# A change to a kernel

A Trainium2 kernel in raw Bass. Each change is traced through the code before it is run; then its result is given, and at the end why.

## The inputs

From the reference program:

~~~python
D_MODEL = 1024
BATCH = 1
SEQ = 256
DEPTH = 2
D_MIX = D_MODEL
DN_HEADS = 4
DN_HEAD_DIM = 128
DN_WIDTH = DN_HEADS * DN_HEAD_DIM
DN_CONV = 4
CHUNK = 64
SC_WIDTH = D_MIX - DN_WIDTH
SC_GROUPS = 4
SC_GROUP_DIM = SC_WIDTH // SC_GROUPS
SC_CONV = 3
D_FF = ((8 * D_MODEL + 3 * 256 - 1) // (3 * 256)) * 256
W_IN_COLS = 4 * DN_WIDTH + 2 * DN_HEADS + 3 * SC_WIDTH
EPS = 1e-6
GRID_W = 64
CTX_LEN = 256
HEAD_DIM = 128
N_HEADS = D_MODEL // HEAD_DIM
N_KV_HEADS = N_HEADS // 4
Q_GROUP = N_HEADS // N_KV_HEADS
Q_BLOCK = 128
ATTN_SCALE = HEAD_DIM ** -0.5
ROPE_THETA = 10000.0
ROPE_PAIRS = HEAD_DIM // 4
CONV_WIDTH = 31
CONV_CH = D_MODEL
POOL_WINDOWS = (2, 4, 8, 16)
POOL_GROUPS = len(POOL_WINDOWS)
POOL_CH = D_MODEL
POOL_GROUP_CH = POOL_CH // POOL_GROUPS
N_BRANCH = 3
D_FF_2 = 2816
FFN_CONV_WIDTH = 3
N_MOD = 6
ATTN_W = N_HEADS * HEAD_DIM
KV_W = N_KV_HEADS * HEAD_DIM
Q_END = ATTN_W
K_END = Q_END + KV_W
V_END = K_END + KV_W
CONV_END = V_END + 2 * CONV_CH
def setup_inputs(seed=0):
    out = dict(first_inputs(seed))
    for name, value in second_inputs(seed + 1).items():
        if name != "x":
            out[name + "_2"] = value
    return out
def setup_inputs(seed=0):
    import zlib
    import numpy as np
    out = dict(_drawn_inputs(seed))
    spreads = {}
    factors = {'dn_norm_g': 5.152,
     'sc_norm_g': 3.256,
     'norm2_g': 3.066,
     'final_norm_g': 2.856,
     'ctx_2': 8.0,
     'c_ctx_2': 4.547,
     'b_ada_2': 5.207,
     'b_in_2': 8.0,
     'q_gain_2': 8.0,
     'k_gain_2': 8.0,
     'conv_dw_b_2': 8.0,
     'conv_ln_g_2': 61.652,
     'conv_ln_b_2': 64.0,
     'conv_pw_b_2': 45.429,
     'pool_scale_2': 7.33,
     'b_out_2': 32.426,
     'ffn_dw_b_2': 23.899}
    for name, (base, spread) in spreads.items():
        noise = np.random.default_rng([zlib.crc32(name.encode()), seed]).standard_normal(out[name].shape)
        drawn = base * np.exp(spread * noise) if base else spread * noise
        out[name] = jnp.asarray(drawn.astype(out[name].dtype))
    for name, factor in factors.items():
        out[name] = (out[name] * factor).astype(out[name].dtype)
    return out
~~~

## The kernel

This version passes the check below. Parts that the changes do not touch are left out, as marked.

~~~python
from contextlib import ExitStack
import concourse.bass as bass
from concourse import mybir
import numpy as np
F32 = mybir.dt.float32
ALU = mybir.AluOpType
ACT = mybir.ActivationFunctionType
AX = mybir.AxisListType
P = 128
D = 1024
KD = D // P
SEQ = 256
CTX = 256
TOK = SEQ + CTX
DEPTH = 2
EPS = 1e-6
LN_EPS = 1e-5
HEADS = 4
CONV = 4
SC_CONV = 3
D_FF = 2816
KF = D_FF // P
W_IN_COLS = 3592
B_AT, SC_AT = 2048, 2056
NE = 2 * HEADS
N_HEADS, KV_HEADS = 8, 2
CW = 31
CPAD = CW // 2
POOLS = (2, 4, 8, 16)
PPAD = max(POOLS) // 2
D_IN = 7680
Q_AT, CONV_AT, GATE_AT, POOL_AT, MIX_AT = 0, 1536, 2560, 3584, 4608
ATTN_SCALE = P ** -0.5
ALPHA = (2 * DEPTH) ** 0.25
GRID_W = 64
ROPE_THETA = 10000.0
N_MOD = 6
PC = 256
SLOTS = 6
BANKS = 4
N_ADA = N_MOD * D // PC
ADA_BANKS = 3
KPARTS = ((0, 8), (8, 8), (16, 6))
P1_BA, P1_QKV, P1_Z, P1_GC, P1_HV, P1_GB, P1_ADA, P1_OUT, P1_FFN, P1_DOWN, P1_ALL = (
    0, 2, 8, 10, 12, 14, 16, 40, 44, 66, 78)
C1_QKV, C1_Z, C1_GC, C1_HV, C1_GB, C1_OUT, C1_FFN, C1_DOWN, C1_ALL = 0, 12, 16, 20, 24, 28, 36, 80, 88
P2_CONV, P2_QKV, P2_POOL, P2_G0, P2_PMIX, P2_G2, P2_PW, P2_G1, P2_OUT, P2_FFN, P2_DOWN, P2_ALL = (
    0, 8, 14, 18, 22, 26, 30, 34, 38, 42, 64, 76)
C2_CONV, C2_QKV, C2_POOL, C2_G0, C2_PMIX, C2_G2, C2_PW, C2_G1, C2_OUT, C2_FFN, C2_DOWN, C2_ALL = (
    0, 16, 28, 36, 44, 52, 60, 68, 76, 84, 128, 136)
P2_AT, C2_AT = DEPTH * P1_ALL, DEPTH * C1_ALL
assert P1_ALL % SLOTS == 0 and C1_ALL % BANKS == 0 and C2_ALL % BANKS == 0
N1_IN, N1_L2, N1_MIX, N1_FFN, N1_ALL = 0, 1, 2, 3, 4
N_FINAL = DEPTH * N1_ALL
V1 = {}
for _name, _n in (("norm1", 8), ("dnw", 48), ("scw", 12), ("dng", 1), ("scg", 4), ("norm2", 8),
                  ("alog", 4), ("dtb", 4), ("ada", 48)):
    V1[_name] = sum(n for _, n in V1.values()), _n
V1_N = sum(n for _, n in V1.values())
V2 = {}
for _name, _n in (("bin", 60), ("qg", 1), ("kg", 1), ("cw", CW * KD), ("cb", 8), ("clg", 8),
                  ("clb", 8), ("pwb", 8), ("psc", 8), ("bout", 8), ("l1g", 8), ("l1b", 8), ("l2g", 8),
                  ("l2b", 8), ("fw", 3 * KF), ("fb", KF)):
    V2[_name] = sum(n for _, n in V2.values()), _n
V2_N = sum(n for _, n in V2.values())
LEVELS = 7
TAB = {}
for _name, _n in (("ident", P), ("upper", P), ("cap", P), ("level", LEVELS * P), ("perm", P), ("cos", SEQ),
                  ("sin", SEQ), ("cnt", len(POOLS) * SEQ), ("one", 1), ("inv_d", 1), ("inv_p", 1), ("eps", 1),
                  ("ln_eps", 1)):
    TAB[_name] = sum(n for _, n in TAB.values()), _n
TAB_N = sum(n for _, n in TAB.values())
def tables():
    m, c = np.meshgrid(np.arange(P), np.arange(P), indexing="ij")
    t = np.arange(SEQ)
    out = {"ident": (m == c), "upper": (m <= c), "cap": np.where(m <= c, 0.0, -3e38)}
    out["level"] = np.concatenate(
        [(m // (2 << s) == c // (2 << s)) & (m % (2 << s) < (1 << s)) & (c % (2 << s) >= (1 << s))
         for s in range(LEVELS)], axis=1)
    half = (c // 32) % 2
    out["perm"] = np.where((half == 0) & (m == c + 32), -1.0, 0.0) + np.where((half == 1) & (m == c - 32), 1.0, 0.0)
    pairs = P // 4
    inv = np.float32(ROPE_THETA) ** (-np.arange(pairs, dtype=np.float32) / np.float32(pairs))
    row, col = (t // GRID_W).astype(np.float32), (t % GRID_W).astype(np.float32)
    ang = np.stack([np.outer(inv, row), np.outer(inv, col)]).astype(np.float32)
    ang = np.repeat(ang[:, None], 2, axis=1).reshape(P, SEQ)
    out["cos"], out["sin"] = np.cos(ang), np.sin(ang)
    cnt = np.stack([np.clip(t - w // 2 + w, 0, SEQ) - np.clip(t - w // 2, 0, SEQ) for w in POOLS])
    out["cnt"] = np.broadcast_to((1.0 / cnt).reshape(1, -1), (P, len(POOLS) * SEQ))
    for name, v in (("one", 1.0), ("inv_d", 1.0 / D), ("inv_p", 1.0 / P), ("eps", EPS), ("ln_eps", LN_EPS)):
        out[name] = np.full((P, 1), v)
    return np.concatenate([out[n].astype(np.float32) for n in TAB], axis=1)
class Order:
    def __init__(self, eng, sem):
        self.eng, self.sem, self.base, self.n, self.outer = eng, sem, 0, 0, []
    def __call__(self, ins):
        self.n += 1
        ins.then_inc(self.sem, 1)
    def wait(self):
        self.eng.wait_ge(self.sem, self.base + self.n)
    def enter(self, i, steps, first=0):
        self.outer.append((self.base, self.n, steps))
        self.base = i * steps + (self.base - first * steps)
    def leave(self, turns):
        base, n, steps = self.outer.pop()
        assert self.n - n == steps, ("steps of a turn", self.n - n, steps)
        self.base, self.n = base, n + steps * turns
def flat(v):
    return v.rearrange("p a b -> p (a b)")
def build(nc, x, ctx_in, cond, vec1, vec_final, vec2, tabs, w_in, w_out, w_gate, w_up, w_down,
          w_ada, w_in2, w_pool, w_pw, w_out2, w_up2, w_down2, out):
    with ExitStack() as ctx:
        def sb(name, cols):
            return ctx.enter_context(nc.sbuf_tensor(name, [P, cols], F32))
        def sem(name):
            return ctx.enter_context(nc.semaphore(name))
        W = sb("W", SLOTS * KD * PC)[:, :].rearrange("p (s k n) -> p s k n", s=SLOTS, k=KD)
        X = sb("X", KD * TOK)[:, :].rearrange("p (k t) -> p k t", k=KD)
        Hn = sb("Hn", KD * TOK)[:, :].rearrange("p (k t) -> p k t", k=KD)
# ... lines 120 to 127 left out
        ARENA = 28100
        arena = sb("arena", ARENA)
        ps = ctx.enter_context(nc.psum_tensor("ps", [P, 8, 512], F32))
        at = [0]
        def take(*dims):
            n = int(np.prod(dims))
            v = arena[:, at[0]:at[0] + n]
            at[0] += n
            assert at[0] <= ARENA, at[0]
            if len(dims) == 2:
                v = v.rearrange("p (a b) -> p a b", b=dims[1])
            if len(dims) == 3:
                v = v.rearrange("p (a b c) -> p a b c", b=dims[1], c=dims[2])
            return v
        def T(name, i=0, n=None):
            a, m = TAB[name]
            return tab[:, a + i:a + i + (n or m)]
        def v1(name, i=0, n=1):
            return p1[:, V1[name][0] + i:V1[name][0] + i + n]
        def v2(L, name, i=0, n=1):
            return p2[:, bass.ds(L * V2_N + V2[name][0] + i, n)]
        ident = T("ident")
        def ada_rows(jj):
            return xpad[0:2, jj % 12, CONV - 1:]
# ... lines 152 to 155 left out
        DT = take(NE, P)
        AT = take(NE, P)
# ... lines 158 to 168 left out
        M = take(NE, P)
        MT = take(NE, P)
        Y = take(NE, P)
# ... lines 172 to 192 left out
        GATES = 3
# ... lines 194 to 207 left out
        vec1_loaded, ctx_loaded = sem("vec1_loaded"), sem("ctx_loaded")
        panel_loaded = [sem(f"panel_loaded{s}") for s in range(SLOTS)]
        panels_done = sem("panels_done")
        drained = [sem(f"drained{b}") for b in range(BANKS)]
        act_order, dve_order, pool_order = sem("act_order"), sem("dve_order"), sem("pool_order")
        squares_ready, sums_ready, root_ready, scale_ready, spread_ready = (
# ... lines 214 to 227 left out
        def done(l, j):
            return l * P1_ALL + (SLOTS + j + 1)
        def out_of(l, c):
            return l * (C1_ALL // BANKS) + (c // BANKS + 2)
        def done2(L, j):
            return P2_AT + L * P2_ALL + SLOTS + j + 1
        def out_of2(L, c):
            return (C2_AT + L * C2_ALL + c) // BANKS + 2
        def rows(w, k0=0, n=KD):
            return w.rearrange("(k p) n -> p k n", p=P)[:, k0:k0 + n, :]
# ... lines 238 to 244 left out
        def width(L):
            return TOK if L == 0 else SEQ
        def streams(v, L):
            return v.rearrange("p (s t) -> p s t", t=SEQ)
        def mod(L, m, k, s):
            a = ((L * N_MOD + m) * KD + k) * 2 + s
            return mods[:, a:a + 1]
        def qk_tiles(L):
            return [(c, t) for c in range(10) for t in range(width(L) // P if c < N_HEADS else TOK // P)]
        def items(L):
            return [(h, t, 0 if t < 2 else SEQ, TOK if t < 2 else CTX) for h in range(N_HEADS) for t in range(width(L) // P)]
        def items_before(L):
            return sum(len(items(n)) for n in range(L))
        O_BANKS = (3, 7)
# ... lines 259 to 267 left out
                def put(j, src):
                    load(at_ + j, at_ + j, src)
                def four(j, first):
                    for n in range(4):
                        put(j + n, wi[:, :, first + n * PC:first + (n + 1) * PC])
# ... lines 273 to 300 left out
        def pool_second(pool):
# ... lines 302 to 304 left out
            for L in range(DEPTH):
                S = width(L) // SEQ
                pool.wait_ge(drained[3], out_of2(L, -1))
                for buf, pad in ((cbuf, CPAD), (pbuf, PPAD)):
                    for a in (0, pad + SEQ):
# ... lines 310 to 312 left out
                for c in range(KD):
                    g = c // 2
                    pool.wait_ge(drained[c % BANKS], out_of2(L, C2_POOL + c))
                    w, size = pbuf[:, c, 0:S, :], 1
                    for n in range(g + 1):
# ... lines 318 to 327 left out
        def act_second(act, order, squares, root):
            def chunk(L, j, c, n):
                act.wait_ge(panels_done, done2(L, j))
                return ps[:, c % BANKS, 0:n]
            for L in range(DEPTH):
                n_tok = width(L)
                S = n_tok // SEQ
                for j in range(4):
                    for c in range(2):
                        src = chunk(L, P2_CONV + 2 * j + 1, 2 + c, n_tok)
                        if j:
                            act.wait_ge(drained[c], out_of2(L, C2_CONV + 4 * (j - 1) + c))
                        act.activation(sg[:, c, 0:n_tok], src, ACT.Sigmoid, bias=v2(L, "bin", 20 + 2 * j + c)).then_inc(drained[2 + c], 1)
                for c in range(12):
                    n = n_tok if c < N_HEADS else TOK
                    dst = qk[:, c, 0:n] if c < 10 else vT[:, c - 10, 0:n]
                    act.activation(dst, chunk(L, P2_QKV + c // 2, c, n), ACT.Identity, bias=v2(L, "bin", c)).then_inc(drained[c % BANKS], 1)
                act.wait_ge(drained[1], out_of2(L, C2_QKV + 9))
                squares(pooled[:, :, 0:n_tok], qk[:, 0:N_HEADS, 0:n_tok])
                squares(ksq, qk[:, N_HEADS:10, :])
                act.wait_ge(pads_ready, 4 * L + 4)
                for c in range(KD):
                    src = streams(chunk(L, P2_POOL + c // 2, c, n_tok), L)
                    act.activation(pbuf[:, c, 0:S, PPAD:PPAD + SEQ], src, ACT.Identity, bias=v2(L, "bin", 28 + c)).then_inc(drained[c % BANKS], 1)
                act.wait_ge(v_turned, L + 1)
                act.activation(flat(vt2), flat(ps[:, 4:6, :]), ACT.Copy).then_inc(v_ready, 1)
                root([SUM2 + S_ALL * L + S_QK], len(qk_tiles(L)))
                todo, a0 = items(L), items_before(L)
                def exp(i):
                    act.wait_ge(max_ready, a0 + i + 1)
                    if i >= 2:
                        act.wait_ge(turn_mm, a0 + i - 1)
                    n = todo[i][3]
                    act.activation(prob[:, i % 2, 0:n], ps[:, 4 + i % 2, 0:n], ACT.Exp, bias=stat[:, 1, i % 4:i % 4 + 1], scale=ATTN_SCALE,
                                   accum_out=stat[:, 2, i % 4:i % 4 + 1]).then_inc(exp_ready, 1)
                def output(i):
                    h, t, _, _ = todo[i]
                    act.wait_ge(o_mm, a0 + i + 1)
                    act.activation(qk[:, h, t * P:(t + 1) * P], ps[:, O_BANKS[i % 2], 0:P], ACT.Copy).then_inc(attn_ready, 1)
# ... lines 367 to 378 left out
                def gates(j, c0, first, nth):
                    for c in range(KD):
                        src = chunk(L, j + c // 2, c0 + c, n_tok)
                        g = 24 * L + KD * nth + c
                        if g >= GATES:
                            act.wait_ge(gated, g - GATES + 1)
                        act.activation(sg[:, g % GATES, 0:n_tok], src, ACT.Sigmoid, bias=v2(L, "bin", first + c)).then_inc(drained[c % BANKS], 1)
                gates(P2_G0, C2_G0, 36, 0)
                for c in range(KD):
                    src = streams(chunk(L, P2_PMIX + c // 2, c, n_tok), L)
                    act.activation(pbuf[:, c, 0:S, PPAD:PPAD + SEQ], src, ACT.Copy, scale=v2(L, "psc", c)).then_inc(drained[c % BANKS], 1)
                gates(P2_G2, C2_G2, 52, 1)
                def variance(nth, s_at, src):
                    act.wait_ge(centred, 3 * L + nth + 1)
                    for k in range(2):
                        squares(pooled[:, 4 * k:4 * k + 4, 0:n_tok], src[:, 4 * k:4 * k + 4, 0:n_tok])
                    root([SUM2 + S_ALL * L + s_at + 1], n_tok // P, "ln_eps")
# ... lines 396 to 399 left out
                for c in range(KD):
                    src = streams(chunk(L, P2_PW + c // 2, c, n_tok), L)
                    act.activation(cbuf[:, c, 0:S, CPAD:CPAD + SEQ], src, ACT.Identity, bias=v2(L, "pwb", c)).then_inc(drained[c % BANKS], 1)
                gates(P2_G1, C2_G1, 44, 2)
                variance(1, S_LN1, X)
# ... lines 405 to 413 left out
        def dve_second(dve, order, invert):
            def chunk(L, j, c, n):
                dve.wait_ge(panels_done, done2(L, j))
                return ps[:, c % BANKS, 0:n]
            dve.sem_inc(aconv_ready, 2)
            for L in range(DEPTH):
                n_tok = width(L)
                S = n_tok // SEQ
# ... lines 422 to 434 left out
                def modulate(n_streams, m):
                    for k in range(KD):
                        for s in range(n_streams):
                            ins = dve.tensor_scalar(Hn[:, k, lo_(s):hi_(s)], X[:, k, lo_(s):hi_(s)], mod(L, m + 1, k, s), mod(L, m, k, s),
                                                    ALU.mult, ALU.add)
                    ins.then_inc(h2_ready, 1)
# ... lines 441 to 445 left out
                for j in range(4):
                    for c in range(2):
                        dve.wait_ge(drained[2 + c], out_of2(L, C2_CONV + 4 * j + 2 + c))
                        k = 2 * j + c
                        dve.scalar_tensor_tensor(out=cbuf[:, k, 0:S, CPAD:CPAD + SEQ], in0=streams(ps[:, c, 0:n_tok], L), scalar=v2(L, "bin", 12 + k),
                                                 in1=streams(sg[:, c, 0:n_tok], L), op0=ALU.add, op1=ALU.mult).then_inc(drained[c], 1)
                dve.wait_ge(drained[1], out_of2(L, C2_CONV + 13))
                dve.wait_ge(pads_ready, 4 * L + 4)
                def depthwise(first, end):
# ... lines 455 to 483 left out
                def maximum(i):
                    s, n = i % 4, todo[i][3]
                    dve.wait_ge(score_mm, a0 + i + 1)
                    order(dve.tensor_reduce(stat[:, 0, s:s + 1], ps[:, 4 + i % 2, 0:n], AX.X, ALU.max))
                    order.wait()
                    dve.tensor_scalar(stat[:, 1, s:s + 1], stat[:, 0, s:s + 1], -ATTN_SCALE, None, ALU.mult).then_inc(max_ready, 1)
# ... lines 490 to 499 left out
                for c in range(KD):
                    g = 24 * L + c
                    dve.wait_ge(drained[c % BANKS], out_of2(L, C2_G0 + c))
                    dve.tensor_tensor(qk[:, c, 0:n_tok], qk[:, c, 0:n_tok], sg[:, g % GATES, 0:n_tok], ALU.mult).then_inc(gated, 1)
                def add_branch(nth, c0, branch):
                    for c in range(KD):
                        g = 24 * L + KD * nth + c
                        dve.wait_ge(drained[c % BANKS], out_of2(L, c0 + c))
                        v = streams(sg[:, g % GATES, 0:n_tok], L)
                        order(dve.tensor_tensor(v, v, branch(c), ALU.mult))
                        order.wait()
                        if g >= KD:
                            dve.wait_ge(gated, g - KD + 1)
                        dve.tensor_tensor(qk[:, c, 0:n_tok], qk[:, c, 0:n_tok], sg[:, g % GATES, 0:n_tok], ALU.add).then_inc(gated, 1)
                depthwise(3, 4)
                dve.drain().then_inc(dw_ready, 1)
                add_branch(1, C2_G2, lambda c: pbuf[:, c, 0:S, PPAD:PPAD + SEQ])
                def centre(nth, s_at, sp_at, src):
                    dve.wait_ge(sums_ready, SUM2 + S_ALL * L + s_at + 1)
                    dve.tensor_copy(scales[:, 0:tiles], ps[:, 7, 0:tiles]).then_inc(scale_ready, 1)
                    dve.wait_ge(spread_ready, SP2 + SP_ALL * L + sp_at + 1)
                    for k in range(KD):
                        ins = dve.tensor_tensor(src[:, k, 0:n_tok], src[:, k, 0:n_tok], ps[:, 4, 0:n_tok], ALU.subtract)
                    ins.then_inc(centred, 1)
                    dve.wait_ge(centred, 3 * L + nth + 1)
                    invert([SUM2 + R_ALL * L + R_CONV + nth], tiles)
                    dve.wait_ge(spread_ready, SP2 + SP_ALL * L + sp_at + 2)
                def layer_norm(nth, s_at, sp_at, gain, bias):
                    centre(nth, s_at, sp_at, X)
                    for k in range(KD):
                        order(dve.tensor_tensor(X[:, k, 0:n_tok], X[:, k, 0:n_tok], ps[:, 5, 0:n_tok], ALU.mult))
                    order.wait()
                    for k in range(KD):
                        order(dve.tensor_scalar(X[:, k, 0:n_tok], X[:, k, 0:n_tok], v2(L, gain, k), v2(L, bias, k), ALU.mult, ALU.add))
                    order.wait()
                def add_gated(j, step, c0, m):
                    for c in range(KD):
                        v = chunk(L, j + c // 2 * step, c0 + c, n_tok)
                        for s in range(S):
                            ins = dve.scalar_tensor_tensor(out=X[:, c, lo_(s):hi_(s)], in0=v[:, lo_(s):hi_(s)], scalar=mod(L, m, c, s),
                                                           in1=X[:, c, lo_(s):hi_(s)], op0=ALU.mult, op1=ALU.add)
                        ins.then_inc(drained[c % BANKS], 1)
                    dve.wait_ge(drained[3], out_of2(L, c0 + 7))
                centre(0, S_CONV, 10, co)
                for k in range(KD):
                    ins = dve.tensor_tensor(co[:, k, 0:n_tok], co[:, k, 0:n_tok], ps[:, 5, 0:n_tok], ALU.mult)
                ins.then_inc(lnorm_ready, 1)
                add_branch(2, C2_G1, lambda c: cbuf[:, c, 0:S, CPAD:CPAD + SEQ])
                add_gated(P2_OUT, 1, C2_OUT, 2)
                layer_norm(1, S_LN1, 12, "l1g", "l1b")
                modulate(S, 3)
                order(dve.memset(abuf[:, :, :, 0:1], 0.0))
                order(dve.memset(abuf[:, :, :, 1 + SEQ:2 + SEQ], 0.0))
                dve.wait_ge(h2_ready, 2 * L + 2)
                order(dve.tensor_scalar(X[:, :, 0:n_tok], X[:, :, 0:n_tok], ALPHA, None, ALU.mult))
                order.wait()
                with dve.Fori(0, KF // 2) as i:
                    order.enter(i, 4)
                    for j in range(3):
                        for c in range(2):
                            src, acc = abuf[:, c, 0:S, j:j + SEQ], streams(sg[:, c, 0:n_tok], L)
                            w = v2(L, "fw", 2 * i + (j * KF + c))
                            if j == 0:
                                dve.wait_ge(drained[c], i + out_of2(L, C2_FFN + c))
                                dve.wait_ge(drained[2 + c], i + out_of2(L, C2_FFN - BANKS + 2 + c))
                                order(dve.tensor_scalar(acc, src, w, v2(L, "fb", 2 * i + c), ALU.mult, ALU.add))
                            else:
                                ins = dve.scalar_tensor_tensor(out=acc, in0=src, scalar=w, in1=acc, op0=ALU.mult, op1=ALU.add)
                                if j == 1:
                                    order(ins)
                                else:
                                    ins.then_inc(aconv_ready, 1)
                        if j < 2:
                            order.wait()
                    for c in range(2):
                        dve.wait_ge(asilu_ready, 2 * i + (2 * (KF // 2) * L + c + 1))
                        dve.wait_ge(panels_done, 2 * i + done2(L, P2_FFN + 1))
                        dve.tensor_tensor(flat(hid2[:, bass.ds(2 * i + c, 1), 0:n_tok]), sg[:, c, 0:n_tok], ps[:, 2 + c, 0:n_tok],
                                          ALU.mult).then_inc(drained[2 + c], 1)
                    order.leave(KF // 2)
                add_gated(P2_DOWN + 2, 3, C2_DOWN, 5)
                layer_norm(2, S_LN2, 14, "l2g", "l2b")
                dve.drain().then_inc(x2_ready, 1)
        def pe_second(pe, sums, spread, panel):
            for L in range(DEPTH):
                n_tok = width(L)
                tiles = n_tok // P
                a_p = P2_AT + L * P2_ALL
                def panel2(j, c, rhs, n=n_tok, turn=0, turn_c=0, **more):
                    panel(a_p + j, turn * 16 + 16 * ((a_p + j) // SLOTS + 1), [turn_c + out_of2(L, c + m - BANKS) for m in range(2)], c,
                          lambda k: rhs[:, k, 0:n], n, **more)
                def four(j, c, rhs):
                    for m in range(4):
                        panel2(j + m, c + 2 * m, rhs)
                def sums2(s_at, src, n=tiles):
                    sums([[src[:, k, t * P:(t + 1) * P] for k in range(KD)] for t in range(n)], T("inv_d"))
                def layer_norm(s_at, src, squares_at):
                    sums2(s_at, src)
                    pe.wait_ge(scale_ready, SUM2 + S_ALL * L + s_at + 1)
                    spread(4, 0, tiles)
                    pe.wait_ge(squares_ready, SQ2 + SQ_ALL * L + squares_at)
                    sums2(s_at + 1, pooled)
                    pe.wait_ge(scale_ready, SUM2 + S_ALL * L + s_at + 2)
                    spread(5, 0, tiles)
                pe.wait_ge(h2_ready, 2 * L + 1)
                for j in range(8):
                    panel2(P2_CONV + j, C2_CONV + 2 * j, Hn)
                for j in range(6):
                    panel2(P2_QKV + j, C2_QKV + 2 * j, Hn, n_tok if j < 4 else TOK)
                four(P2_POOL, C2_POOL, Hn)
                pe.wait_ge(drained[3], out_of2(L, C2_QKV + 11))
                for t in range(4):
                    for v in range(KV_HEADS):
                        e = KV_HEADS * t + v
                        last = pe.transpose(ps[:, 4 + e // 4, e % 4 * P:(e % 4 + 1) * P], vT[:, v, t * P:(t + 1) * P], ident)
                last.then_inc(v_turned, 1)
                pe.wait_ge(squares_ready, SQ2 + SQ_ALL * L + 2)
                cells = qk_tiles(L)
                sums([[(pooled[:, c, :] if c < N_HEADS else ksq[:, c - N_HEADS, :])[:, t * P:(t + 1) * P]] for c, t in cells], T("inv_p"))
                pe.wait_ge(scale_ready, SUM2 + S_ALL * L + S_QK + 1)
                pe.wait_ge(v_ready, L + 1)
                def norm_spread(c):
                    spread(4 + c % 3, cells.index((c, 0)), sum(m == c for m, _ in cells))
                for c in range(3):
                    norm_spread(c)
                for c in range(10):
                    pe.wait_ge(rotated, 10 * L + c + 1)
                    pe.matmul(ps[:, 4 + c % 3, 0:SEQ], T("perm"), qk[:, c, 0:SEQ], start=True, stop=True).then_inc(perm_ready, 1)
                    if c + 3 < 10:
                        pe.wait_ge(rope_done, 10 * L + c + 1)
                        norm_spread(c + 3)
                pe.wait_ge(rope_done, 10 * L + 10)
                pe.wait_ge(drained[3], out_of2(L, C2_POOL + 7))
                todo, a0 = items(L), items_before(L)
                def score(i):
                    h, t, k0, n = todo[i]
                    if i >= 2:
                        pe.wait_ge(exp_ready, a0 + i - 1)
                    pe.matmul(ps[:, 4 + i % 2, 0:n], qk[:, h, t * P:(t + 1) * P], qk[:, N_HEADS + h // (N_HEADS // KV_HEADS), k0:k0 + n],
                              start=True, stop=True).then_inc(score_mm, 1)
                score(0)
                score(1)
                for i, (h, t, k0, n) in enumerate(todo):
                    kv = h // (N_HEADS // KV_HEADS)
                    pe.wait_ge(prob_ready, a0 + i + 1)
                    if i:
                        pe.wait_ge(probT_ready, a0 + i)
                    for m in range(n // P):
                        last = pe.transpose(ps[:, 6, m * P:(m + 1) * P], prob[:, i % 2, m * P:(m + 1) * P], ident)
                    last.then_inc(turn_mm, 1)
                    if i + 2 < len(todo):
                        score(i + 2)
                    pe.wait_ge(probT_ready, a0 + i + 1)
                    if i >= 2:
                        pe.wait_ge(attn_ready, a0 + i - 1)
                    for m in range(n // P):
                        last = pe.matmul(ps[:, O_BANKS[i % 2], 0:P], vt2[:, k0 // P + m, kv * P:(kv + 1) * P], probT[:, i % 2, m * P:(m + 1) * P],
                                         start=(m == 0), stop=(m == n // P - 1))
                    last.then_inc(o_mm, 1)
                pe.wait_ge(attn_ready, a0 + len(todo))
                four(P2_G0, C2_G0, Hn)
                pe.wait_ge(pooled_ready, KD * (L + 1))
                for j in range(4):
                    panel2(P2_PMIX + j, C2_PMIX + 2 * j, pooled[:, 2 * j:2 * j + 2, :], part=(0, 2), k_all=2)
                four(P2_G2, C2_G2, Hn)
                pe.wait_ge(dw_ready, L + 1)
                layer_norm(S_CONV, co, 4)
                pe.wait_ge(lsilu_ready, KD * (L + 1))
                four(P2_PW, C2_PW, co)
                four(P2_G1, C2_G1, Hn)
                pe.wait_ge(gated, 24 * (L + 1))
                four(P2_OUT, C2_OUT, qk)
                pe.wait_ge(drained[3], out_of2(L, C2_OUT + 7))
                layer_norm(S_LN1, X, 6)
                with pe.Fori(0, 3) as i:
                    pe.wait_ge(h2_ready, 2 * L + 2)
                    for j in range(6):
                        panel2(P2_FFN + j, C2_FFN + 2 * j, Hn, turn=i, turn_c=3 * i)
                for j in range(18, 22):
                    panel2(P2_FFN + j, C2_FFN + 2 * j, Hn)
                with pe.Fori(0, 2) as i:
                    pe.wait_ge(drained[3], out_of2(L, C2_FFN + 43))
                    for j in range(6):
                        panel2(P2_DOWN + j, C2_DOWN + j // 3 * 2, hid2, turn=i, turn_c=i, part=KPARTS[j % 3], k_all=KF)
                pe.wait_ge(drained[3], out_of2(L, C2_DOWN + 7))
                layer_norm(S_LN2, X, 8)
        @block.sync
        def _(sp):
            sp.dma_start(X1, x).then_inc(loaded, 16)
            sp.dma_start(tab[:, :], tabs).then_inc(loaded, 16)
            sp.sem_inc(panels_done, SLOTS)
            for b in range(BANKS):
                sp.sem_inc(drained[b], 1)
            def load(panel, j, src, waited=False):
                s = j % SLOTS
                if not waited:
                    sp.wait_ge(panels_done, panel + 1)
                sp.dma_start(W[:, s, 0:src.shape[1], 0:src.shape[2]], src).then_inc(panel_loaded[s], 16)
            with sp.Fori(0, DEPTH) as l:
# ... lines 699 to 730 left out
        def _(pool):
# ... lines 732 to 734 left out
            with pool.Fori(0, DEPTH) as l:
                pool.wait_ge(drained[3], out_of(l, -1))
                pool.dma_start(p1[:, :], vec1[l]).then_inc(vec1_loaded, 16)
                pool.wait_ge(at_ready, l + 1)
# ... lines 739 to 746 left out
        def _(act):
            order = Order(act, act_order)
            act.wait_ge(loaded, 32)
            def squares(dst, src):
                act.activation(dst, src, ACT.Square).then_inc(squares_ready, 1)
            def root(nth, n, eps="eps"):
                act.wait_ge(sums_ready, nth[0] + 1)
                act.activation(roots[:, 0:n], ps[:, 7, 0:n], ACT.Sqrt, bias=T(eps)).then_inc(root_ready, 1)
            def evacuate(l, j, c, dst, func=ACT.Copy):
                act.wait_ge(panels_done, done(l, j))
                act.activation(dst, ps[:, c % BANKS, 0:SEQ], func).then_inc(drained[c % BANKS], 1)
            def ada(l, jj):
                act.wait_ge(panels_done, done(l, P1_ADA + jj))
                if jj >= 12:
                    act.wait_ge(ada_turned, N_ADA * l + (jj - 11))
                act.activation(ada_rows(jj), ps[0:2, jj % ADA_BANKS, 0:PC], ACT.Copy).then_inc(ada_out, 1)
            act.wait_ge(cond_loaded, 16)
            act.activation(cnd, cnd, ACT.Silu).then_inc(cond_ready, 1)
            with act.Fori(0, DEPTH) as l:
                order.enter(l, 5)
                norm = l * N1_ALL
                act.wait_ge(drained[3], out_of(l, -1))
                for k in range(2):
                    squares(sq1[:, 4 * k:4 * k + 4, :], X1[:, 4 * k:4 * k + 4, :])
# ... lines 771 to 831 left out
                root([norm + N1_MIX], 16)
                act.wait_ge(drained[3], out_of(l, C1_OUT + 7))
                for k in range(2):
                    squares(sq1[:, 4 * k:4 * k + 4, :], X1[:, 4 * k:4 * k + 4, :])
                root([norm + N1_FFN], 2)
                with act.Fori(0, KF // 2) as i:
                    for c in range(2):
                        act.wait_ge(panels_done, done(l, P1_FFN) + 2 * i)
                        act.wait_ge(drained[2 + c], out_of(l, C1_FFN - BANKS + 2 + c) + i)
                        act.activation(gs1[:, c, :], ps[:, c, 0:SEQ], ACT.Silu).then_inc(drained[c], 1)
                order.leave(DEPTH)
            act.wait_ge(drained[3], out_of(DEPTH - 1, C1_DOWN + 7))
            for k in range(2):
                squares(sq1[:, 4 * k:4 * k + 4, :], X1[:, 4 * k:4 * k + 4, :])
# ... lines 846 to 849 left out
        def _(dve):
            order = Order(dve, dve_order)
            def invert(nth, n):
                dve.wait_ge(root_ready, nth[0] + 1)
                dve.reciprocal(scales[:, 0:n], roots[:, 0:n]).then_inc(scale_ready, 1)
            def chunk(l, j, c):
                dve.wait_ge(panels_done, done(l, j))
                return ps[:, c % BANKS, 0:SEQ]
            def normalise(norm, spreads, gain, dst):
                invert([norm], 2)
                dve.wait_ge(spread_ready, spreads)
                for k in range(KD):
                    dve.scalar_tensor_tensor(out=dst[:, k, :], in0=X1[:, k, :], scalar=gain(k), in1=ps[:, 4, 0:SEQ],
                                             op0=ALU.mult, op1=ALU.mult).then_inc(h_ready, 1)
            def tiles(v):
                return v.rearrange("p (n h) -> p n h", n=2)
# ... lines 866 to 868 left out
            with dve.Fori(0, DEPTH) as l:
# ... lines 870 to 884 left out
                for c0 in range(0, 12, 2):
                    for j in range(CONV):
                        for c in range(c0, c0 + 2):
                            w = v1("dnw", j * 12 + c)
                            src = xpad[:, c, j:j + SEQ]
                            if j == 0:
                                dve.wait_ge(drained[c % BANKS], out_of(l, C1_QKV + c))
                                order(dve.tensor_scalar(qkv[:, c, :], src, w, None, ALU.mult))
                            else:
# ... lines 894 to 907 left out
                for c in range(4):
                    dve.wait_ge(drained[c], out_of(l, C1_GC + c))
                    dve.tensor_tensor(spad[:, c, SC_CONV - 1:], chunk(l, P1_HV + c // 2, C1_HV + c), gc[:, c, :], ALU.mult).then_inc(drained[c], 1)
                dve.wait_ge(turned, 2 * l + 2)
# ... lines 912 to 929 left out
                dve.tensor_tensor(flat(qkT), flat(ps[:, 6:8, :]), flat(DT), ALU.mult)
                dve.wait_ge(drained[3], out_of(l, C1_HV + 3))
                for j in range(SC_CONV):
                    for c in range(4):
# ... lines 934 to 941 left out
                for c in range(4):
                    dve.wait_ge(drained[c], out_of(l, C1_GB + c))
                    dve.tensor_tensor(ysc[:, c, :], ysc[:, c, :], gb[:, c, :], ALU.mult).then_inc(y_ready, 1)
                dve.wait_ge(blocks_ready, l * LEVELS + 1)
# ... lines 946 to 953 left out
                for h in range(HEADS):
                    order(dve.tensor_scalar(kbg[:, h, :], ktok[:, HEADS + h, :], bge[:, HEADS + h:HEADS + h + 1], None, ALU.mult))
                    order(dve.tensor_scalar(kdec[:, h, :], ktok[:, h, :], DT[:, h, P - 1:P], None, ALU.mult))
                dve.tensor_tensor(qdec, qdec, qkv[:, 0:HEADS, P:SEQ], ALU.mult).then_inc(keys_ready, 1)
                for s in range(1, LEVELS):
                    dve.wait_ge(inv_mm, l * (2 * LEVELS - 1) + (2 * s + 1))
                    if s < LEVELS - 1:
                        if s == 1:
                            dve.wait_ge(inv_turned, l + 1)
                        else:
                            dve.wait_ge(inv_m, l * LEVELS + s)
                        dve.tensor_tensor(flat(M), flat(M), flat(ps[:, 6:8, :]), ALU.subtract)
                    dve.tensor_tensor(flat(MT), flat(MT), flat(ps[:, 4:6, :]), ALU.subtract).then_inc(inv_m, 1)
                invert([norm + N1_MIX], 16)
                dve.wait_ge(ada_turned, N_ADA * l + N_ADA)
                dve.tensor_tensor(mods[:, bass.ds(l * (N_MOD * KD * 2), N_MOD * KD * 2)].rearrange("p (k c) -> p k c", c=2),
                                  ps[:, 3, 0:N_MOD * KD * 2].rearrange("p (k c) -> p k c", c=2),
                                  v1("ada", 0, N_MOD * KD).unsqueeze(2).to_broadcast([P, N_MOD * KD, 2]),
                                  ALU.add).then_inc(mods_ready, 1)
                for i in range(2):
                    dve.wait_ge(spread_ready, l * 6 + 4 + i)
                    for h in range(HEADS):
                        ins = dve.scalar_tensor_tensor(out=mix1[:, 4 * i + h, :], in0=(odn, ysc)[i][:, h, :],
                                                       scalar=v1("dng") if i == 0 else v1("scg", h),
                                                       in1=ps[:, 4 + 2 * i + h // 2, h % 2 * SEQ:(h % 2 + 1) * SEQ],
                                                       op0=ALU.mult, op1=ALU.mult)
                        order(ins)
                order.wait()
                dve.wait_ge(drained[3], out_of(l, C1_Z + 3))
                dve.tensor_tensor(mix1[:, 0:4, :], mix1[:, 0:4, :], zs, ALU.mult).then_inc(mix_ready, 1)
                for c in range(KD):
                    v = chunk(l, P1_OUT + c // 2, C1_OUT + c)
                    dve.tensor_tensor(X1[:, c, :], X1[:, c, :], v, ALU.add).then_inc(drained[c % BANKS], 1)
                normalise(norm + N1_FFN, l * 6 + 6, lambda k: v1("norm2", k), H1)
                with dve.Fori(0, KF // 2) as i:
                    for c in range(2):
                        dve.wait_ge(drained[c], out_of(l, C1_FFN + c) + i)
                        dve.wait_ge(panels_done, done(l, P1_FFN + 1) + 2 * i)
                        dve.tensor_tensor(hid1[:, bass.ds(2 * i + c, 1), :].rearrange("p a t -> p (a t)"), gs1[:, c, :],
                                          ps[:, 2 + c, 0:SEQ], ALU.mult).then_inc(drained[2 + c], 1)
                for c in range(KD):
                    v = chunk(l, P1_DOWN + 2 + c // 2 * 3, C1_DOWN + c)
                    dve.tensor_tensor(X1[:, c, :], X1[:, c, :], v, ALU.add).then_inc(drained[c % BANKS], 1)
                order.leave(DEPTH)
            dve.wait_ge(vec2_loaded, 32)
            normalise(N_FINAL, 6 * DEPTH + 1, lambda k: pf[:, k:k + 1], X1)
            dve_second(dve, order, invert)
        @block.tensor
        def _(pe):
            def sums(lhs, weight):
                for i, parts in enumerate(lhs):
                    for n, part in enumerate(parts):
                        last = pe.matmul(ps[:, 7, i:i + 1], part, weight, start=(n == 0), stop=(n == len(parts) - 1))
                last.then_inc(sums_ready, 1)
            def spread(bank, first, n):
                for i in range(n):
                    last = pe.matmul(ps[:, bank + i // 4, i % 4 * P:(i % 4 + 1) * P],
                                     scales[:, first + i:first + i + 1].to_broadcast([P, P]), ident, start=True, stop=True)
                last.then_inc(spread_ready, 1)
            def norm_of_x(norm, squared):
                pe.wait_ge(squares_ready, squared)
                sums([[sq1[:, k, t * P:(t + 1) * P] for k in range(KD)] for t in range(2)], T("inv_d"))
                pe.wait_ge(scale_ready, norm + 1)
                spread(4, 0, 2)
            def panel(j, loads, frees, c, rhs, n_tok, part=(0, KD), k_all=KD):
                s = j % SLOTS
                k0, kn = part
                pe.wait_ge(panel_loaded[s], loads)
                for n in range(2):
                    b = (c + n) % BANKS
                    if k0 == 0:
                        pe.wait_ge(drained[b], frees[n])
                    for k in range(kn):
                        last = pe.matmul(ps[:, b, 0:n_tok], W[:, s, k, n * P:(n + 1) * P], rhs(k0 + k),
                                         start=(k0 + k == 0), stop=(k0 + k == k_all - 1))
                last.then_inc(panels_done, 1)
            def loads1(l, j):
                return l * (16 * P1_ALL // SLOTS) + 16 * (j // SLOTS + 1)
            def panel1(l, j, c, rhs, turn=0, **more):
                turn_c = more.pop("turn_c", 0)
                panel(j, loads1(l, j) + 16 * turn, [out_of(l, c + n - BANKS) + turn_c for n in range(2)], c,
                      lambda k: rhs[:, k, 0:SEQ], SEQ, **more)
            def problems(bank, lhs, rhs):
                for e in range(NE):
                    last = pe.matmul(ps[:, bank + e // 4, e % 4 * P:(e % 4 + 1) * P], lhs(e), rhs(e), start=True, stop=True)
                return last
            def heads(bank, *products):
                for h in range(HEADS):
                    for n, (lhs, rhs) in enumerate(products):
                        last = pe.matmul(ps[:, bank, h * P:(h + 1) * P], lhs(h), rhs(h), start=(n == 0), stop=(n == len(products) - 1))
                return last
            def ada_columns(l, jj):
                for n in range(2):
                    c = 2 * (2 * jj + n)
                    last = pe.matmul(ps[:, 3, c:c + 2], ada_rows(jj)[:, n * P:(n + 1) * P], ident[0:2, 0:2], start=True, stop=True)
                last.then_inc(ada_turned, 1)
            def ada(l, jj):
                j = P1_ADA + jj
                s = j % SLOTS
                pe.wait_ge(panel_loaded[s], loads1(l, j))
                if jj >= ADA_BANKS:
                    pe.wait_ge(ada_out, N_ADA * l + (jj - ADA_BANKS + 1))
                    ada_columns(l, jj - ADA_BANKS)
                for k in range(KD):
                    last = pe.matmul(ps[0:2, jj % ADA_BANKS, 0:PC], cnd[:, k, :], W[:, s, k, :], start=(k == 0), stop=(k == KD - 1))
                last.then_inc(panels_done, 1)
            def tile_of(v, first):
                return lambda e: v[:, first + e % HEADS, e // HEADS * P:(e // HEADS + 1) * P]
            pe.wait_ge(loaded, 32)
            pe.wait_ge(cond_ready, 1)
            with pe.Fori(0, DEPTH) as l:
                norm = l * N1_ALL
                norm_of_x(norm + N1_IN, 8 * l + 2)
                pe.wait_ge(h_ready, 16 * l + 8)
                for j in range(2):
                    pe.wait_ge(panel_loaded[P1_BA + j], loads1(l, P1_BA + j))
                    for k in range(KD // 2):
                        last = pe.matmul(ps[0:NE, 5, 0:SEQ], W[:, P1_BA + j, k, 0:NE], H1[:, KD // 2 * j + k, :],
                                         start=(j == 0 and k == 0), stop=(j == 1 and k == KD // 2 - 1))
                    last.then_inc(panels_done, 1)
                for j in range(2):
                    panel1(l, P1_QKV + j, C1_QKV + 2 * j, H1)
                pe.wait_ge(ba_out, l + 1)
                for t in range(2):
                    last = pe.matmul(ps[:, 6, NE * t:NE * (t + 1)], ba_rows[:, t * P:(t + 1) * P], ident[0:NE, 0:NE], start=True, stop=True)
                last.then_inc(ba_turned, 1)
                for j in range(2, 8):
                    panel1(l, P1_QKV + j, C1_QKV + 2 * j, H1)
                pe.wait_ge(squares_ready, 8 * l + 4)
                sums([[sq1[:, c, t * P:(t + 1) * P]] for c in range(8) for t in range(2)], T("one"))
                for j in range(2):
                    panel1(l, P1_GC + j, C1_GC + 2 * j, H1)
                pe.wait_ge(scale_ready, norm + (N1_L2 + 1))
                spread(4, 0, 8)
                spread(6, 8, 8)
                for j in range(2):
                    panel1(l, P1_HV + j, C1_HV + 2 * j, H1)
                pe.wait_ge(qk_ready, 2 * l + 2)
                pe.wait_ge(silu_ready, 12 * l + 12)
                for bank, first in ((4, HEADS), (6, 2 * HEADS)):
                    src = tile_of(qkv, first)
                    for e in range(NE):
                        last = pe.transpose(ps[:, bank + e // 4, e % 4 * P:(e % 4 + 1) * P], src(e), ident)
                    last.then_inc(turned, 1)
                for j in range(2):
                    panel1(l, P1_GB + j, C1_GB + 2 * j, H1)
                pe.wait_ge(g_ready, l + 1)
                pe.wait_ge(vtok_ready, l + 1)
                pe.matmul(ps[:, 6, 0:NE], T("upper"), glog, start=True, stop=True).then_inc(cum_ready, 1)
                pe.wait_ge(ktok_ready, l + 1)
                problems(4, lambda e: glog[:, e:e + 1].to_broadcast([P, P]), lambda e: T("upper")).then_inc(cum_ready, 1)
                for b in range(BANKS):
                    pe.wait_ge(drained[b], out_of(l, C1_GB + b))
                for jj in range(2):
                    ada(l, jj)
                pe.wait_ge(diff_ready, l + 1)
                problems(6, tile_of(qkv, HEADS), tile_of(qkv, HEADS)).then_inc(kk_ready, 1)
                ada(l, 2)
                pe.wait_ge(exps_ready, l + 1)
                problems(4, lambda e: beta[:, e:e + 1].to_broadcast([P, P]), lambda e: ident).then_inc(kk_ready, 1)
                ada(l, 3)
# ... lines 1115 to 1123 left out
                for s in range(1, LEVELS):
                    B = Bt[:, s % 2, :].rearrange("p (e c) -> p e c", e=NE)
# ... lines 1126 to 1168 left out
                with pe.Fori(0, 3) as i:
                    pe.wait_ge(h_ready, 16 * l + 16)
                    for j in range(6):
                        panel1(l, P1_FFN + j, C1_FFN + 2 * j, H1, turn=i, turn_c=3 * i)
                for j in range(18, 22):
                    panel1(l, P1_FFN + j, C1_FFN + 2 * j, H1)
                with pe.Fori(0, 2) as i:
                    pe.wait_ge(drained[3], out_of(l, C1_FFN + 43))
                    for j in range(6):
                        panel1(l, P1_DOWN + j, C1_DOWN + j // 3 * 2, hid1, turn=i, turn_c=i, part=KPARTS[j % 3], k_all=KF)
            norm_of_x(N_FINAL, 8 * DEPTH + 2)
            pe_second(pe, sums, spread, panel)
def kernel(**inputs):
    import concourse.bacc as bacc
    from concourse.bass_utils import run_bass_kernel_spmd
    a = {n: np.asarray(v) for n, v in inputs.items()}
    def columns(v):
        return np.ascontiguousarray(v.reshape(-1, P).T)
    def layers(pack):
        return np.stack([np.concatenate(pack(l), axis=1) for l in range(DEPTH)])
    def every(v):
        return np.broadcast_to(v[None, :], (P, v.shape[0]))
    def tokens(v):
        return np.ascontiguousarray(v[0].reshape(-1, KD, P).transpose(2, 1, 0))
# ... lines 1193 to 1206 left out
    args = {n: nc.dram_tensor(n, v.shape, F32, kind="ExternalInput").ap() for n, v in arrays.items()}
    out = nc.dram_tensor("out", (P, KD, SEQ), F32, kind="ExternalOutput").ap()
# ... lines 1209 to 1212 left out
~~~

## The check

Each version is built for the chip and then run in the instruction-level simulator with its race detector on. The run must end, and the outputs must be finite and agree with the reference within bounds. A version can fail by a data race, a semaphore race, a deadlock, NaN or inf, wrong values, a read of memory that it has not written, or a refusal by the build. The simulator fills memory that was never written with NaN and refuses most reads of bytes that still belong to an earlier tile.

## Change 1, to the kernel above

~~~diff
--- before.py
+++ after.py
@@ -36,7 +36,7 @@
 ROPE_THETA = 10000.0
 N_MOD = 6
 PC = 256
-SLOTS = 6
+SLOTS = 3
 BANKS = 4
 N_ADA = N_MOD * D // PC
 ADA_BANKS = 3
~~~

### Trace

1. One hunk: `SLOTS = 6` becomes `SLOTS = 3`. It touches the shape of `W`, the list `panel_loaded`, the start value of `panels_done`, the helpers `done` and `done2`, the slot index `j % SLOTS`, and the load counts in `loads1` and `panel2`. No PSUM bank or operand shape changes.

2. Space and build. `W` shrinks from 6·8·256·4 = 49152 to 24576 bytes per partition. The assertion `P1_ALL % SLOTS == 0` holds: 78 = 3·26. `W[:, P1_BA + j, ...]` uses slots 0 and 1, and `panel_loaded[P1_BA + j]` exists for both. Nothing here goes out of bounds in the printed lines.

3. Do the counts of `panels_done` still agree? `sp.sem_inc(panels_done, SLOTS)` gives 3. `load` waits for `panel + 1`, so panel 3 waits for 4, which is one panel finished, panel 0, the former user of slot 0. `done(0, j)` is 3 + j + 1, the value once panel j has ended. Layer 1 adds 78. Both sides moved together, so these close.

4. Can fewer slots deadlock? PE takes panels in index order, and the load of panel j needs only panel j-3 to end. Panel j needs its own load plus `drained` waits that do not involve slots. No cycle appears. The sync loop (699 to 730) and parts of the second loader are left out, so their literals cannot be read.

5. Load counts in straight code: `l * (16 * P1_ALL // SLOTS) + 16 * (j // SLOTS + 1)`. Per layer a slot gets 26 loads, 16·78//3 = 416. Panel 2 waits for 16 on slot 2; panel 43 waits on slot 1 for 16·15 = 240, its fifteenth load there. Panel 0 of layer 1 waits for 432, load 27. Right throughout straight code.

6. Do the PE loops also scale? `with pe.Fori(0, 3) as i:` runs `for j in range(6)` with `panel1(l, P1_FFN + j, ..., turn=i, turn_c=3 * i)`, and the wait is `loads1(l, j) + 16 * turn`. Six panels per turn meant one load per slot with six slots. With three slots, each slot is loaded twice per turn, 32 counts, but the term is still 16.

7. By hand, layer 0, slot 2. Turn 0: panel 44 waits for 16·(14+1) = 240, and panel 47 for 256; both are right. Turn 1: j = 0 is panel 50, whose own load brings the count to 16·(16+1) = 272. The code waits for 240 + 16 = 256, already reached by panel 47's load. Turn 2: panel 56 needs 304 but waits for 272. Static panel 62 waits for 16·21 = 336, which is right again.

8. Does another wait order panel 50's read after its DMA? The DMA `sp.dma_start(W[:, s, ...], src).then_inc(panel_loaded[s], 16)` is released by `panels_done` at 51, when panel 47 ends. PE meanwhile runs panels 48 and 49 and reaches panel 50. Its other waits are `h_ready` and `drained[b]`, which the evacuating engines raise for earlier banks; none waits for this DMA. The read of `W[:, 2, k, ...]` and the DMA write to slot 2 are therefore unordered. The Trainium skill on DMA completion takes only the full semaphore increment as evidence that the data has landed; 256 says nothing about this transfer.

9. Later consequence: panel 50 can end before its load does, letting panel 53's load go out on the same slot and semaphore. Two transfers could then fill one count, a possible semaphore race, but it is downstream of step 8.

10. Other places: the down loop in layer 0 has panel 72 waiting for 368 + 16 = 384 instead of 400. `panel2` uses `turn * 16` in both of its loops, with the same shortfall. The ACT and DVE waits such as `done(l, P1_FFN) + 2 * i` count panels, not slots, and stay right.

11. Weighing: the missing order exists on every schedule, since the wait at panel 50 is satisfied before its load is even released. Stale weights giving wrong values depend on timing, because two panels of matmuls may let the DMA land first. The mixed count of step 9 is also only possible. With the race detector on, the forecast is a data race between the weight DMA and the PE read of `W`, first in the gate/up loop of layer 0.

Verdict before the run: it fails with a data race (chance of passing: 3 in 100).

### Result

The version failed with a data race.

~~~text
RaceCondition: Single-core race (core 0)
READ(W) without proper synchronization with prior op WRITE(W) that updates panel_loaded2 to 272, but this READ only waited on panel_loaded2 >= 256. The prior op is SDMA packets on HWDGE queue of SP (qSPDynamicHW) engines 0,1,2,3,4,5,6,7,8,9,10,11,12,13,14,15 (#52 on engine 0).
Prior Instruction I-352 :  SP DMACopy out=[dt.float32@W_set+4096:[[6144, 128], [256, 8], [1, 256]], R64[SP_bcreg0_lo:SP_bcreg0_hi]] in=[dt.float32@w_gate_set:R[SP_tmp_350][[2816, 128], [360448, 8], [1, 256]], R64[SP_bcreg0_lo:SP_bcreg0_hi]] queue=qSPDynamicHW mode=Copy oob_is_err=True cce_op=AluOpType.bypass single_packet=False ant_dge_precooked=True  update:S[panel_loaded2]+=16
Current Instruction I-7586 :  PE Matmult wait:S[drained0]>=R[PE_tmp_7583] out=[dt.float32@ps_set:[[4096, 128], [1, 256]]] in=[dt.float32@Hn_set:[[4096, 128], [1, 256]], dt.float32@W_set+4096:[[6144, 128], [1, 128]]] start_tensor_calc=True stop_tensor_calc=False tile_size=(128, 128) tile_position=(0, 0) 
~~~

## Trying a fix

Steps 6 and 7 found this fault: the READ of slot 2 by panel 50 waited for panel_loaded2 >= 256, while its w_gate load brings it to 272. Each six-panel turn must add 16 * 6 // SLOTS, in panel1 and, per step 10, panel2.

~~~diff
--- before.py
+++ after.py
@@ -587,5 +587,5 @@
                 a_p = P2_AT + L * P2_ALL
                 def panel2(j, c, rhs, n=n_tok, turn=0, turn_c=0, **more):
-                    panel(a_p + j, turn * 16 + 16 * ((a_p + j) // SLOTS + 1), [turn_c + out_of2(L, c + m - BANKS) for m in range(2)], c,
+                    panel(a_p + j, turn * (16 * 6 // SLOTS) + 16 * ((a_p + j) // SLOTS + 1), [turn_c + out_of2(L, c + m - BANKS) for m in range(2)], c,
                           lambda k: rhs[:, k, 0:n], n, **more)
                 def four(j, c, rhs):
@@ -1032,5 +1032,5 @@
             def panel1(l, j, c, rhs, turn=0, **more):
                 turn_c = more.pop("turn_c", 0)
-                panel(j, loads1(l, j) + 16 * turn, [out_of(l, c + n - BANKS) + turn_c for n in range(2)], c,
+                panel(j, loads1(l, j) + 16 * 6 // SLOTS * turn, [out_of(l, c + n - BANKS) + turn_c for n in range(2)], c,
                       lambda k: rhs[:, k, 0:SEQ], SEQ, **more)
             def problems(bank, lhs, rhs):
~~~

With 32 counts per turn, panel 50 waits for 240 + 32 = 272, panel 56 for 304 and panel 72 for 400, each its own load. The same term closes all four PE loops, and step 9's early release goes with it. No load now waits on a later panel, so no deadlock is added. The remaining risk is the left-out loader, which may hold a wait or slot literal made for six slots, likely in calls that use waited. Chance of passing: 83 in 100.

The patched version passed the check.

The pass bears out the recounted waits under the race detector and shows that the left-out loader's literals, a named risk, do not break the check with three slots; the patched version was not run on a chip. It cures the fault: each loop panel waits for its own load, with no extra order, and `SLOTS = 3` stays whole. The printed lines show no other place to mend. No run tested the `panel2` hunk alone, so its need rests on the count, which falls short there in the same way, and not on a message.

## Why change 1 failed

The deciding rule is arithmetic from the code: a loop that advances six panels a turn must raise its load count by 16 for each load that a slot gets in that turn. Before the change, six panels over six slots made that one load, so a bare 16 was right. The Trainium skill's DMA page adds that only the full increment shows that the data has landed, so a chip could multiply the stale weights of an earlier panel: a real harm, timing permitting (not run).

The trace in hindsight. Steps 6 to 8 decided it and hold. Recounted too: the static panel 62 needs 336 and waits for 336, so only the loop turns after the first fell short.

Step 4 partly rested on the left-out sync loop; the patched version, still with three slots, settles its deadlock doubt in the simulator. The shortfalls that step 10 names in the down loop and in `panel2`, and the mixed count of step 9 that follows from an early panel end, are removed by the repair. None of these is shown by the failing version's message.

To carry over. When the number of ring slots changes, recount how many loads each slot gets per turn of every hardware loop, because a semaphore step written as a bare 16 holds only while one turn uses each slot once.
